# A change to a kernel

A Trainium2 kernel in raw Bass. Each change is traced through the code before it is run; then its result is given, and at the end why.

## The inputs

From the reference program:

~~~python
D_MODEL = 1024
BATCH = 1
SEQ = 1024
DEPTH = 2
DEC_BATCH = 8
DEC_SEQ = 8
PAST_LEN = 4096
PAGE_SIZE = 128
N_A = DEPTH // 2
N_B = DEPTH - N_A
CONV_W = 31
E_A = 2 * D_MODEL
HEAD_DIM = 64
N_HEADS = D_MODEL // HEAD_DIM
E_B = N_HEADS * HEAD_DIM
PLE_DIM = 256
Q_BLOCK = 128
F_BIAS_INIT = 3.0
EPS = 1e-6
kernel_name = 'yoco_conformer_fox_decode_step'
_drawn_inputs = setup_inputs
def setup_inputs(seed: int = 0) -> dict:
    key = jax.random.key(seed)
    ks = jax.random.split(key, 32)
    n_pages = PAST_LEN // PAGE_SIZE
    n_used = DEC_BATCH * n_pages
    n_pool = n_used + max(1, n_used // 4)
    f32 = jnp.float32
    def nrm(k, shape, scale):
        return jax.random.normal(k, shape, f32) * scale
    perm = jax.random.permutation(ks[0], n_pool)
    page_table = perm[:n_used].reshape(DEC_BATCH, n_pages).astype(jnp.int32)
    return {
        'x_prompt': nrm(ks[1], (BATCH, SEQ, D_MODEL), 1.0),
        'x_sample': nrm(ks[2], (DEC_BATCH, DEC_SEQ, D_MODEL), 1.0),
        'state_conv': nrm(ks[3], (N_A, DEC_BATCH, CONV_W - 1, E_A), 1.0),
        'cache_k': nrm(ks[4], (n_pool, PAGE_SIZE, N_HEADS, HEAD_DIM), 1.0),
        'cache_v': nrm(ks[5], (n_pool, PAGE_SIZE, N_HEADS, HEAD_DIM), 1.0),
        'cache_logf': jax.nn.log_sigmoid(F_BIAS_INIT + nrm(ks[6], (n_pool, PAGE_SIZE, N_HEADS), 1.0)),
        'page_table': page_table,
        'p_prompt': nrm(ks[7], (DEPTH, BATCH, SEQ, PLE_DIM), 1.0),
        'p_sample': nrm(ks[8], (DEPTH, DEC_BATCH, DEC_SEQ, PLE_DIM), 1.0),
        'a_norm': 1.0 + nrm(ks[9], (N_A, D_MODEL), 0.02),
        'a_w_in': nrm(ks[10], (N_A, D_MODEL, 3 * E_A), D_MODEL ** -0.5),
        'a_conv_w': nrm(ks[11], (N_A, CONV_W, E_A), CONV_W ** -0.5),
        'a_conv_b': nrm(ks[12], (N_A, E_A), 0.02),
        'a_ln_g': 1.0 + nrm(ks[13], (N_A, E_A), 0.02),
        'a_ln_b': nrm(ks[14], (N_A, E_A), 0.02),
        'a_w_out': nrm(ks[15], (N_A, E_A, D_MODEL), E_A ** -0.5),
        'kv_norm': 1.0 + nrm(ks[16], (D_MODEL,), 0.02),
        'kv_w': nrm(ks[17], (D_MODEL, 2 * E_B + N_HEADS), D_MODEL ** -0.5),
        'kv_k_norm': 1.0 + nrm(ks[18], (HEAD_DIM,), 0.02),
        'kv_f_bias': F_BIAS_INIT + nrm(ks[19], (N_HEADS,), 0.1),
        'b_norm': 1.0 + nrm(ks[20], (N_B, D_MODEL), 0.02),
        'b_w_q': nrm(ks[21], (N_B, D_MODEL, 2 * E_B), D_MODEL ** -0.5),
        'b_q_norm': 1.0 + nrm(ks[22], (N_B, HEAD_DIM), 0.02),
        'b_w_out': nrm(ks[23], (N_B, E_B, D_MODEL), E_B ** -0.5),
        'ple_w': nrm(ks[24], (DEPTH, PLE_DIM, D_MODEL), PLE_DIM ** -0.5),
        'ple_gate_w': nrm(ks[25], (DEPTH, D_MODEL, D_MODEL), D_MODEL ** -0.5),
    }
def setup_inputs(seed=0):
    import zlib
    import numpy as np
    out = dict(_drawn_inputs(seed))
    spreads = {}
    factors = {'cache_logf': 3.185,
     'a_conv_b': 4.768,
     'a_ln_g': 7.443,
     'a_ln_b': 8.0,
     'kv_norm': 2.84,
     'kv_k_norm': 2.833,
     'b_norm': 8.0,
     'b_q_norm': 8.0}
    for name, (base, spread) in spreads.items():
        noise = np.random.default_rng([zlib.crc32(name.encode()), seed]).standard_normal(out[name].shape)
        drawn = base * np.exp(spread * noise) if base else spread * noise
        out[name] = __import__('jax').numpy.asarray(drawn.astype(out[name].dtype))
    for name, factor in factors.items():
        out[name] = (out[name] * factor).astype(out[name].dtype)
    return out
~~~

## The kernel

This version passes the check below. Parts that the changes do not touch are left out, as marked.

~~~python
from contextlib import ExitStack
import concourse.bass as bass
from concourse import mybir
F32 = mybir.dt.float32
F32R = mybir.dt.float32r
BF16 = mybir.dt.bfloat16
I32 = mybir.dt.int32
ALU = mybir.AluOpType
ACT = mybir.ActivationFunctionType
AX_X = mybir.AxisListType.X
ds = bass.ds
P = 128
D = 1024
KD = D // P
SEQ = 1024
DB, DS = 8, 8
RS = DB * DS
# ... lines 18 to 23 left out
H, HD = 16, 64
PAIRS = H // 2
# ... lines 26 to 31 left out
NQ = SEQ // P
# ... lines 33 to 38 left out
U_CONV, U_OUT, U_PLE, U_K, U_V, U_F, U_Q, U_Z, U_TAIL = 0, 48, 64, 72, 80, 88, 89, 97, 105
# ... lines 40 to 42 left out
TILE = 4352
def atleast(eng, sem, value):
    if not isinstance(value, int) or value > 0:
        eng.wait_ge(sem, value)
def flat(ap):
    return ap.rearrange("p a n -> p (a n)")
def build(nc, xT, pT, wA, wO, wP, wB, wW, cw, est, cst, fcon, bcon, ck, cv, clf, ptab,
          yT, cpT, csT, kT, vR, lfT):
    zT = nc.dram_tensor("zT_scr", (NCH, P, R), F32, kind="Internal").ap()
    qT = nc.dram_tensor("qT_scr", (PAIRS, P, R), F32, kind="Internal").ap()
    gT = nc.dram_tensor("gT_scr", (PAIRS, P, R), F32, kind="Internal").ap()
    lfG = nc.dram_tensor("lfG_scr", (DB * H, PAST), F32, kind="Internal").ap()
# ... lines 55 to 60 stand in the diff
        class Map:
            def __init__(self, at):
                self.at = at
            def __call__(self, name, shape, dt=F32):
                n = 2 if dt == BF16 else 4
                for s in shape[1:]:
                    n *= s
                t = nc.alloc_sbuf_tensor_at(name, shape, dt, offset=self.at)
                self.at += (n + 31) // 32 * 32
                assert self.at <= sbuf_end, (name, self.at, sbuf_end)
                return t
        def sem(name):
            return ctx.enter_context(nc.semaphore(name))
        PS = ctx.enter_context(nc.psum_tensor("PS", [P, 8, 512], F32))
# ... lines 75 to 77 left out
        FCON = m("FCON", [P, 3, P])
        IDENT, ONES, BONES = FCON[:, 0, :], FCON[:, 1, :], FCON[:, 2, :]
# ... lines 80 to 89 left out
        HH = m("HH", [P, KD, R], F32R)
        HL = m("HL", [P, KD, R], F32R)
        at_c = m.at
        CC = m("CC", [P, NCH, R])
# ... lines 94 to 96 left out
        WL = [m(f"WL{s}", [P, SLOT], F32R) for s in range(2)]
# ... lines 98 to 118 left out
        PL = m("PL", [P, 2, R], F32R)
# ... lines 120 to 130 left out
        KN = m("KN", [P, R])
# ... lines 132 to 134 left out
        PB = [m(f"PB{s}", [P, 3, 512], BF16) for s in range(2)]
        assert m.at <= at_r
# ... lines 137 to 142 stand in the diff
        SMP = [m(f"SMP{s}", [P, 1]) for s in range(2)]
        RIP = [m(f"RIP{s}", [P, 1]) for s in range(2)]
# ... lines 145 to 147 left out
        QD = m("QD", [P, PAIRS, 32])
        OE = m("OE", [P, 2 * HD])
        assert m.at <= at_h
        m = Map(at_h)
        KV = [m(f"KV{s}", [P, GP, D]) for s in range(4)]
        PP = [m("PP0", [P, SEQ])]
        m = Map(at_c)
        SC = m("SC", [P, PAST + P])
        PT = [m(f"PT{s}", [P, SEQ]) for s in range(2)]
        PP.append(m("PP1", [P, SEQ]))
        OD = m("OD", [P, 4 * HD])
        assert m.at <= at_c + 7 * TILE
        m = Map(at_c + 7 * TILE)
        CB = m("CB", [96, PAST + RS], BF16)
# ... lines 162 to 183 stand in the diff
        WOF.append(Map(at_c)("WOF7", [P, D]))
        YS = Map(at_c + 7 * TILE)("YS", [RS, D])
        ZSM = Map(at_c + 8 * TILE)("ZSM", [P, PAIRS, RS])
        s_con, s_pt = sem("con_in"), sem("ptab_in")
        s_xin = [sem(f"xin{k}") for k in range(KD)]
        s_raw = [sem(f"raw_in{s}") for s in range(2)]
        s_hi, s_lo, s_unit = sem("whi"), sem("wlo"), sem("unit_done")
        s_sq0, s_st0, s_sd0, s_rc0 = sem("sq0"), sem("stat0"), sem("sd0"), sem("rstd0")
        s_t0, s_hh, s_h = sem("h_f32"), sem("h_hi"), sem("h_lo")
        s_est = [sem(f"est_in{s}") for s in range(2)]
        s_pad, s_u, s_zst, s_cst = (sem(x) for x in ("pad", "u", "z_out", "state_out"))
        s_prod, s_add, s_tap, s_c, s_csum = (sem(x) for x in ("prod", "add", "tap", "conv", "csum"))
        s_slot, s_eva = sem("slot_mm"), sem("slot_copied")
        s_mmu, s_mu, s_xc, s_sq1, s_var, s_sd1, s_rc1 = (
            sem(x) for x in ("mu_mm", "mu", "xc", "sq1", "var_mm", "sd1", "rstd1"))
        s_sqp = sem("sq1_pairs")
        s_t1, s_y1, s_m, s_mh, s_ml = (sem(x) for x in ("lnx", "lny", "m_f32", "m_hi", "m_lo"))
        s_z1 = [sem(f"z_in{s}") for s in range(2)]
        s_x1in, s_x1 = sem("x_in2"), sem("x1")
        s_xh, s_xl, s_prin, s_ph, s_pl = (sem(x) for x in ("x_hi", "x_lo", "p_in", "p_hi", "p_lo"))
        s_gate, s_sgp, s_t2, s_x2, s_sq2, s_ss2, s_st2, s_sd2, s_rc2 = (
            sem(x) for x in ("gate_mm", "gate_sig", "ple_prod", "x2", "sq2", "sumsq2", "stat2", "sd2", "rstd2"))
        s_g, s_gh, s_gl = sem("hkv_f32"), sem("hkv_hi"), sem("hkv_lo")
        s_kc, s_sq3, s_n, s_rs, s_rc, s_kn, s_kst = (
            sem(x) for x in ("kvq_copy", "sq3", "norm_mm", "norm_sd", "norm_rstd", "normed", "kq_out"))
        s_tr, s_vr, s_vst, s_zc = (sem(x) for x in ("v_transposed", "v_rows", "v_out", "z_silu"))
        s_gst = [sem(f"g_out{s}") for s in range(2)]
# ... lines 211 to 217 stand in the diff
        s_s, s_mx, s_nm, s_p, s_ri, s_pn, s_trp, s_ev, s_pv, s_o, s_ou, s_po = (
            sem(x) for x in ("scores", "row_max", "neg_max", "exp", "rinv", "probs", "p_transposed", "pt",
                             "pv", "o", "out_mm", "out_added"))
        s_dd, s_qn, s_sc, s_dmx, s_gmx, s_gm, s_ex, s_td, s_dv, s_rd, s_ridn, s_od, s_oe, s_oe2, s_to, s_os = (
            sem(x) for x in ("pages_used", "new_scores", "sc_copied", "group_max", "dec_max", "dec_neg_max", "dec_exp",
                             "d_transposed", "ptd", "dec_sum", "dec_rinv", "dec_o", "dec_o_heads", "dec_o_dup",
                             "dec_o_t", "dec_o_done"))
        s_zsm = sem("silu_z_in")
        s_wof, s_oz, s_ys, s_yc, s_yt, s_y = (
            sem(x) for x in ("wof_in", "oz", "ys_mm", "ys", "ys_t", "x3"))
        s_zero, s_braw, s_m4, s_end = sem("zero"), sem("braw_in"), sem("m4_in"), sem("y_out")
        block = ctx.enter_context(nc.Block())
        def paired(eng, n, body):
            for i in (0, 1):
                body(i, i, 0)
            with eng.Fori(1, n // 2 - 1) as i:
                body(2 * i, 0, i)
                body(2 * i + 1, 1, i)
            for i in (n - 2, n - 1):
                body(i, i % 2, i // 2)
        def at(t, i):
            return t[i] if isinstance(i, int) else t[ds(i, 1)].rearrange("x a b -> (x a) b")
# ... lines 240 to 255 left out
        SLOT_BANK = ((0, 1, 2), (3, 4, 0), (1, 2, 3))
# ... lines 257 to 261 left out
        order = (0, 7, 1, 6, 2, 5, 3, 4)
# ... lines 263 to 267 left out
        def started(b):
            return not (isinstance(b, int) and b == 0)
# ... lines 270 to 277 left out
        def _(sp):
            def raw(u, src, s, n=KD * P):
                atleast(sp, s_lo, u - 1)
                sp.dma_start(RAW[s][:, 0:n], src).then_inc(s_raw[s], 16)
# ... lines 282 to 332 left out
            def ple_loads(l, u0):
                with sp.Fori(0, KD // 2) as i:
                    for s in range(2):
                        raw(u0 + 2 * i + s, at(wP[l], 2 * i + s), (u0 + s) % 2, SLOT)
            ple_loads(0, U_PLE)
            for u in range(U_K, U_K + 2):
                raw(u, wB[u - U_K], u % 2)
# ... lines 340 to 349 stand in the diff
                    for kk in range(GP):
                        page = sp.value_load(PTAB[0:1, ds(NPG * b + GP * (t % NG) + kk, 1)], min_val=0,
# ... lines 352 to 354 left out
                        sp.dma_start(KV[t % 4][:, kk, :], at(ck if t < NG else cv, page)).then_inc(s_kv[t % 4], 16)
# ... lines 356 to 358 left out
            sp.wait_ge(s_ou, 16 * DB - 15)
# ... lines 360 to 364 left out
        def group(pe, st, s, xh, xl, nk, ready=None, first=True, last=True, off=0, base=0):
            for k in range(nk):
# ... lines 367 to 369 left out
                for r, (a, b) in enumerate(RCH):
# ... lines 371 to 373 left out
                    mm = pe.matmul(out, WL[s][:, kk], xh[:, k, a:b], start=False, stop=last and k == nk - 1)
            return mm
        def colsum(pe, st, src, first=True, last=True, w=None):
            for r, (a, b) in enumerate(RCH):
                mm = pe.matmul(bank(st, r)[:, 0:b - a], ONES if w is None else w, src[:, a:b], start=first, stop=last)
            return mm
        @block.tensor
        def _(pe):
# ... lines 382 to 385 left out
            def chunk(n, s, i):
                first = isinstance(n, int) and n == 0
                for kind in range(3):
                    w = (s + kind) % 2
                    pe.wait_ge(s_lo, 3 * n + kind + 1)
                    for r, (a, b) in enumerate(RCH):
# ... lines 392 to 396 left out
                        for k in range(KD):
# ... lines 398 to 402 left out
                            mm = pe.matmul(out, WL[w][:, kk], HH[:, k, a:b], start=False, stop=k == KD - 1)
# ... lines 404 to 493 left out
            def att_step(b, par, bh):
                real = not (isinstance(b, int) and b == DB)
                for t in range(16 if real else 1):
                    if real and t > NG:
                        decode_transpose(b, t - NG)
                    if real:
                        scores(b, t, par, bh)
                    if started(b) or t > 0:
                        prompt_transpose(b, t)
                    if t == 0 and started(b):
                        prompt_pv(b - 1, NQ - 1)
                    if real and t < NG:
                        decode_scores(b, t)
                    if t == 0 and started(b):
                        pe.wait_ge(s_oe2, b)
                        pe.wait_ge(s_ev, evacs(b, -1))
                        pe.transpose(PS[:, 6, 0:P], OE[:], IDENT).then_inc(s_to, 1)
                    if real and t > NG:
                        decode_pv(b, t)
                    if started(b) and real:
                        out_product(b, t, par, bh)
                    if real and t >= 2 and t % 2 == 0:
                        prompt_pv(b, t // 2 - 1)
                    if real and t == NG - 1:
                        new_scores(b)
                    if real and t == NG:
                        pe.wait_ge(s_ex, 9 * b + 1)
                        atleast(pe, s_os, b)
                        pe.wait_ge(s_ev, evacs(b, t - 1))
                        pe.transpose(PS[:, 6, 0:P], SC[:, PAST:PAST + P], IDENT).then_inc(s_td, 1)
                        decode_transpose(b, 0)
                        decode_pv(b, t)
# ... lines 526 to 533 stand in the diff
                    out = PS[:, 2 * hl + c, :]
                    pe.matmul(out[:, 0:e - a], BCON[0:96, B_SP + P * hl:B_SP + P * hl + P], CP[par][:, a:e],
                              start=True, stop=False)
# ... lines 537 to 544 stand in the diff
                pe.wait_ge(s_pn, 16 * b + t)
                nb = order[tp // 2] + 1
                for c in range((nb + 3) // 4):
# ... lines 548 to 557 left out
                    for k in range(4 * c, min(nb, 4 * c + 4)):
                        mm = pe.transpose(PS[:, 5 + c, P * (k % 4):P * (k % 4) + P],
                                          PP[tp % 2][:, P * k:P * k + P], IDENT)
                    mm.then_inc(s_trp, 1)
            def decode_scores(b, t):
# ... lines 563 to 570 left out
                for x in range(2):
                    for j in range(4):
                        p = 2 * j + x
                        mm = pe.matmul(PS[32 * j:32 * j + 32, 4, :], QD[:, p, :], KV[t % 4][:, :, P * p:P * p + P],
                                       start=False, stop=x == 1)
                mm.then_inc(s_dd, 1)
            def new_scores(b):
                pe.wait_ge(s_sc, 9 * b + NG)
                out = PS[:, 4, 0:RS]
                pe.matmul(out, BCON[0:96, B_SD:B_SD + P], CB[:, PAST:PAST + RS], start=True, stop=False)
                mn = slice(B_MN + RS * b, B_MN + RS * b + RS) if isinstance(b, int) else ds(B_MN + RS * b, RS)
                pe.matmul(out, BCON[:, B_ID:B_ID + P], BCON[:, mn], start=False, stop=False)
                for x in range(2):
                    for j in range(4):
                        p = 2 * j + x
                        mm = pe.matmul(PS[32 * j:32 * j + 32, 4, 0:RS], QD[:, p, :], KNW[:, p, :],
# ... lines 587 to 601 stand in the diff
                pe.wait_ge(s_dv, 9 * b + j + 1)
                pe.wait_ge(s_ev, evacs(b, NG + j - (2 if j else 1)))
                for kk in range(GP):
                    mm = pe.transpose(PS[:, 6, P * kk:P * kk + P], SC[:, 512 * j + P * kk:512 * j + P * kk + P], IDENT)
                mm.then_inc(s_td, 1)
            def decode_pv(b, t):
# ... lines 608 to 612 left out
                for kk in range(GP):
                    for g in range(4):
                        mm = pe.matmul(PS[32 * g:32 * g + 32, 4, 0:4 * HD], PTD[j % 2][:, kk, 32 * g:32 * g + 32],
# ... lines 616 to 621 left out
                mm.then_inc(s_dd, 1)
            def prompt_pv(b, i):
# ... lines 624 to 627 left out
                for k in range(order[i] + 1):
                    for hl in range(2):
                        mm = pe.matmul(PS[HD * hl:HD * hl + HD, 7, 0:P], VP[:, k, HD * hl:HD * hl + HD],
                                       PT[hl][:, P * k:P * k + P], start=k == 0, stop=k == order[i])
                mm.then_inc(s_pv, 1)
# ... lines 633 to 635 left out
            pe.wait_ge(s_zc, PAIRS)
            steps(pe, att_step)
# ... lines 638 to 650 stand in the diff
                pe.wait_ge(s_wof, 16 * PAIRS)
                for c in range(2):
                    mm = pe.matmul(PS[0:RS, c, :], OS[:, p, :], WOF[p][:, 512 * c:512 * c + 512], start=p == 0,
                                   stop=p == PAIRS - 1)
            mm.then_inc(s_ys, 1)
            pe.wait_ge(s_yc, 1)
            for k in range(KD):
                mm = pe.transpose(PS[:, 2, RS * k:RS * k + RS], YS[:, P * k:P * k + P], FCON[0:RS, 0, 0:RS])
            mm.then_inc(s_yt, 1)
# ... lines 660 to 662 left out
        def _(act):
            def hi(u, half_u, s, n=KD * P, conv=False):
# ... lines 665 to 685 left out
            def sigmoid_b(n, s, fills, r):
# ... lines 687 to 689 left out
                for dst, x, y, dec in u_place(UX[s], r):
                    src = PS[:, SLOT_BANK[0][r], x:y]
# ... lines 692 to 816 left out
            def h_hi(base):
                for k in range(KD):
                    act.wait_ge(s_g, base + k + 1)
                    act.activation(GH[:, k, :], (KN, SQ3)[k % 2][:], ACT.Copy).then_inc(s_gh, 1)
# ... lines 821 to 825 left out
            def norm(p, keys=True):
                act.wait_ge(s_n, p + 1)
                atleast(act, s_kn, p)
                scale, eps = (1.0 / HD, C_EPS) if keys else (1.0, C_EPQ)
# ... lines 830 to 832 left out
                g.then_inc(s_rs, 1)
            def square3(p, s, copies):
# ... lines 835 to 843 stand in the diff
                square3(m, s, m + 1)
            def v_unit(m, s, i):
# ... lines 846 to 851 stand in the diff
                if isinstance(m, int) and m == 0:
                    norm(PAIRS - 1)
            def q_unit(m, s, i):
                hi_next(U_Q, s, i)
                if isinstance(m, int) and m < 2:
# ... lines 857 to 862 stand in the diff
                square3(PAIRS + m, s, 2 * PAIRS + m + 1)
            def z_unit(m, s, i):
                if not (isinstance(m, int) and m == PAIRS - 1):
# ... lines 866 to 871 stand in the diff
                for r, (a, b) in enumerate(RCH):
                    g = act.activation(KC[s][:, a:b], bank(1 - s, r)[:, 0:b - a], ACT.Silu)
# ... lines 874 to 891 left out
            def att_step(b, par, bh):
                real = not (isinstance(b, int) and b == DB)
                for t in range(16 if real else 1):
                    item, hl = order[t // 2], t % 2
                    if real and t > NG:
                        decode_keys_first(b, t)
                    if t == NG:
                        act.wait_ge(s_qn, b + 1)
                        act.activation(SC[:, PAST:PAST + RS], PS[:, 4, 0:RS], ACT.Copy).then_inc(s_sc, 1)
                    if started(b) or t > 0:
                        tp = (t - 1) % 16
                        bb = b if t else b - 1
                        n = P * (order[tp // 2] + 1)
                        atleast(act, s_pv, NQ * bb + tp // 2)
                        for c in range((n + 511) // 512):
                            a, e = 512 * c, min(n, 512 * c + 512)
                            act.wait_ge(s_trp, evacs(bb, tp, c))
                            act.activation(PT[tp % 2][:, a:e], PS[:, 5 + c, 0:e - a], ACT.Copy).then_inc(s_ev, 1)
                    if not real:
                        continue
                    n = P * (item + 1)
                    act.wait_ge(s_nm, 16 * b + t + 1)
                    atleast(act, s_trp, evacs(b, t - 2) if started(b) or t > 1 else 0)
                    act.activation(PP[hl][:, 0:n], PS[:, 2 * hl:2 * hl + 2, :].rearrange("p a n -> p (a n)")[:, 0:n],
                                   ACT.Exp, bias=NMX[hl][:], accum_out=SMP[hl][:]).then_inc(s_p, 1)
                    if t < NG:
                        if isinstance(b, int) and b == t == 0:
                            for s in range(2):
                                act.wait_ge(s_gst[s], 16 * PAIRS // 2)
                        act.wait_ge(s_dd, 16 * b + t + 1)
                        atleast(act, s_td, 9 * b)
                        act.activation(SC[:, 512 * t:512 * t + 512], PS[:, 4, :], ACT.Copy).then_inc(s_sc, 1)
                        continue
                    j = t - NG
                    if j == 0:
                        act.wait_ge(s_gm, b + 1)
                        atleast(act, s_rd, b)
                        dec_exp(NG)
                        dec_exp(0)
                        act.wait_ge(s_td, 9 * b + 1)
                        atleast(act, s_dd, 16 * b)
                        act.activation(PTN[:], PS[0:RS, 6, 0:P], ACT.Copy).then_inc(s_dv, 1)
                    if j < NG - 1:
                        dec_exp(j + 1)
                    if j == 0:
                        decode_keys_first(b, t)
# ... lines 938 to 962 left out
        def _(pool):
            def lo(u, s, n=KD * P):
# ... lines 965 to 989 left out
            def csum(n):
                pool.wait_ge(s_c, n + 1)
                pool.wait_ge(s_csum, n + 1)
                src = tile(CC, n)
# ... lines 994 to 1025 left out
            def p_lo(l):
                for j in range(2):
                    pool.wait_ge(s_ph, 2 * l + j + 1)
                    pool.tensor_tensor(PL[:, j, :], PR[:, j, :], PH[:, j, :].bitcast(F32),
                                       ALU.subtract).then_inc(s_pl, 1)
            def ple(l, u0):
# ... lines 1032 to 1038 left out
                        add2(m - 1)
                paired(pool, KD, unit)
            lo(U_PLE, 0, SLOT)
# ... lines 1042 to 1050 stand in the diff
                pool.dma_start(vR[0:SEQ, cols].rearrange("(c p) n -> p c n", p=P), VR[:, 0:SEQ // P, :]).then_inc(s_vst, 16)
                pool.dma_start(vR[SEQ:R, cols], VR[0:RS, SEQ // P, :]).then_inc(s_vst, 16)
            def store_g(m, s):
                pool.wait_ge(s_zc, m + 1)
                pool.dma_start(at(gT, m), KC[s][:]).then_inc(s_gst[s], 16)
            def store_past(c, s):
# ... lines 1057 to 1068 stand in the diff
                    for hl in range(2):
                        dst = QD[HD * hl:HD * hl + HD, :, :].rearrange("p (j x) n -> p j x n", x=2)[
                            :, :, x, 16 * x + DS * hl:16 * x + DS * hl + DS]
                        src = qT.rearrange("(j x) p n -> p j x n", x=2)[HD * hl:HD * hl + HD, :, x, cols]
                        pool.dma_start(dst, src).then_inc(s_qd, 16)
                hs = slice(H * b, H * b + H) if isinstance(b, int) else ds(H * b, H)
                for x in range(3):
                    pool.dma_start(CB[32 * x:32 * x + H, 0:PAST], cPa[x, hs, :]).then_inc(s_cb, 16)
            def row(t, i, a, e):
                return t[i, :, a:e] if isinstance(i, int) else t[ds(i, 1), :, a:e].rearrange("x a b -> (x a) b")
            def load_vz(b):
                cols = slice(P * b, P * b + P) if isinstance(b, int) else ds(P * b, P)
                pool.dma_start(VP[:], vR[0:SEQ, cols].rearrange("(c p) n -> p c n", p=P)).then_inc(s_vp, 16)
                pool.dma_start(ZP[:], row(gT, b, 0, SEQ)).then_inc(s_zp, 16)
            def pads():
                for s in range(2):
                    pool.wait_ge(s_pst[s], 64)
                for s in range(2):
                    pool.memset(CP[s][:], 0.0).then_inc(s_pad2, 1)
# ... lines 1088 to 1094 left out
                pool.tensor_copy(BCON[:], BRAW[:]).then_inc(s_bcon, 1)
            def new_kv():
                pool.wait_ge(s_vst, 32 * PAIRS)
# ... lines 1098 to 1147 stand in the diff
            paired(pool, PAIRS, k_unit)
            paired(pool, PAIRS, v_unit)
            lo(U_Q, U_Q % 2)
            store_v(PAIRS - 1)
            store_past(PAIRS - 1, 1)
            paired(pool, PAIRS, q_unit)
            paired(pool, PAIRS, z_unit)
            store_g(PAIRS - 1, 1)
# ... lines 1156 to 1162 stand in the diff
                    load_vz(b)
# ... lines 1164 to 1177 stand in the diff
            pool.wait_ge(s_od, DB)
            for p in range(PAIRS):
                pool.dma_start(WOF[p][:], wW[p]).then_inc(s_wof, 16)
            p_lo(1)
            pool.wait_ge(s_ys, 1)
            lo(U_TAIL, U_TAIL % 2, SLOT)
            ple(1, U_TAIL)
        @block.vector
        def _(dve):
# ... lines 1187 to 1256 left out
            for k in range(KD):
                dve.wait_ge(s_xh, k + 1)
                dve.tensor_tensor(XL[:, k, :], X2[:, k, :], XH[:, k, :].bitcast(F32), ALU.subtract).then_inc(s_xl, 1)
# ... lines 1260 to 1263 left out
            def h_split(base, gain):
                for k in range(KD + 1):
# ... lines 1266 to 1270 left out
                    if k > 0:
                        dve.wait_ge(s_gh, base + k)
                        dve.tensor_tensor(GL[:, k - 1, :], (KN, SQ3)[(k - 1) % 2][:], GH[:, k - 1, :].bitcast(F32),
                                          ALU.subtract).then_inc(s_gl, 1)
            def norm(p, s, gain):
                dve.wait_ge(s_rs, p + 1)
# ... lines 1277 to 1282 stand in the diff
                dve.wait_ge(s_tr, m + 1)
                if isinstance(m, int) and m == 0:
                    dve.wait_ge(s_kn, PAIRS)
                else:
                    dve.wait_ge(s_vst, 32 * m)
                for c in range(2):
                    dve.tensor_copy(VR[:, 4 * c:4 * c + 4, :], PS[:, c, :].rearrange("p (c n) -> p c n", n=P))
                dve.tensor_copy(VR[0:RS, SEQ // P, :], PS[0:RS, 2, 0:P]).then_inc(s_vr, 1)
# ... lines 1291 to 1293 left out
            def past_sums():
# ... lines 1295 to 1297 left out
                dve.tensor_tensor_scan(CUM[:, 1:], LFP[:], LFP[:], CUM[:, 0:1], ALU.add, ALU.bypass).then_inc(s_cum, 1)
                dve.wait_ge(s_cum, 2)
# ... lines 1300 to 1305 stand in the diff
                    dve.wait_ge(s_vres, 1 + 4 * c + 2 * x)
                    dve.tensor_scalar(PB[s][:, x, :], v, 1.0, None, ALU.mult).then_inc(s_pb if x == 2 else s_vres, 1)
                    if x < 2:
                        dve.wait_ge(s_vres, 2 + 4 * c + 2 * x)
                        dve.tensor_tensor(v, v, PB[s][:, x, :], ALU.subtract).then_inc(s_vres, 1)
# ... lines 1311 to 1320 left out
            dve.wait_ge(s_unit, U_K - U_OUT)
# ... lines 1322 to 1327 left out
            dve.wait_ge(s_kst, 16 * PAIRS)
# ... lines 1329 to 1341 left out
            dve.tensor_tensor(E, E, S, ALU.mult).then_inc(s_f, 1)
            dve.wait_ge(s_f, 4)
# ... lines 1344 to 1349 stand in the diff
                dve.scalar_tensor_tensor(out=A, in0=A, scalar=1.0 / odd, in1=S, op0=ALU.add,
                                         op1=ALU.mult).then_inc(s_f, 1)
            dve.wait_ge(s_f, 12)
# ... lines 1353 to 1371 left out
            def att_step(b, par, bh):
                real = not (isinstance(b, int) and b == DB)
                for t in range(16 if real else 1):
                    item, hl = order[t // 2], t % 2
# ... lines 1376 to 1399 left out
                    if t == NG and real:
                        dve.wait_ge(s_sc, 9 * b + NG + 1)
                        dve.tensor_reduce(MXD[:, NG:NG + 1], SC[:, PAST:PAST + RS], AX_X, ALU.max).then_inc(s_dmx, 1)
# ... lines 1403 to 1407 left out
                    if real:
                        dve.wait_ge(s_p, 16 * b + t + 1)
                        atleast(dve, s_pn, 16 * b + t - 1)
                        dve.reciprocal(RIP[hl][:], SMP[hl][:]).then_inc(s_ri, 1)
                        dve.wait_ge(s_ri, 16 * b + t + 1)
                        dve.tensor_scalar(PP[hl][:, 0:n], PP[hl][:, 0:n], RIP[hl][:], None, ALU.mult).then_inc(s_pn, 1)
                    if t == 0 and started(b):
                        prompt_o(b - 1, NQ - 1, 1 - par)
                        dve.wait_ge(s_to, b)
                        cols = slice(DS * b - DS, DS * b) if isinstance(b, int) else ds(DS * b - DS, DS)
                        for x in range(2):
                            src = PS[HD * x:HD * x + HD, 6, 0:P].rearrange("p (j x q) -> p j x q", x=2, q=DS)[:, :, x, :]
# ... lines 1420 to 1426 stand in the diff
                        dve.tensor_tensor(x, PS[:, 5, :], x, ALU.add).then_inc(s_po, 1)
                    if not real:
                        continue
                    if t >= 2 and hl == 0:
                        prompt_o(b, t // 2 - 1, par)
# ... lines 1432 to 1435 left out
            def prompt_o(b, i, par):
                dve.wait_ge(s_pv, NQ * b + i + 1)
                if i == 0:
                    dve.wait_ge(s_zp, 16 * (b + 1))
                    if not (isinstance(b, int) and b < 2):
                        dve.wait_ge(s_ou, 16 * b - 16)
                c = slice(P * order[i], P * order[i] + P)
                dve.tensor_tensor(OP[par][:, c], PS[:, 7, 0:P], ZP[:, c], ALU.mult).then_inc(s_o, 1)
# ... lines 1444 to 1505 left out
    for part in range(3):
        bcon[32 * part + hq // DS, B_SD + hq] = 1
        for hl in range(2):
# ... lines 1509 to 1547 left out
~~~

## The check

Each version is built for the chip and then run in the instruction-level simulator with its race detector on. The run must end, and the outputs must be finite and agree with the reference within bounds. A version can fail by a data race, a semaphore race, a deadlock, NaN or inf, wrong values, a read of memory that it has not written, or a refusal by the build. The simulator fills memory that was never written with NaN and refuses most reads of bytes that still belong to an earlier tile.

## Change 1, to the kernel above

~~~diff
--- before.py
+++ after.py
@@ -55,6 +55,8 @@
     cPr = nc.dram_tensor("cPr_scr", (3, H, SEQ), BF16, kind="Internal").ap()
     cPa = nc.dram_tensor("cPa_scr", (3, DB * H, PAST), BF16, kind="Internal").ap()
     cNw = nc.dram_tensor("cNw_scr", (3, H, RS), BF16, kind="Internal").ap()
+    kX = nc.dram_tensor("kX_scr", (PAIRS, 2, P, SEQ), F32, kind="Internal").ap()
+    qX = nc.dram_tensor("qX_scr", (PAIRS, 2, P, SEQ), F32, kind="Internal").ap()
     with ExitStack() as ctx:
         sbuf_base = (nc.sbuf_base + 31) // 32 * 32
         sbuf_end = nc.sbuf_usable_end
@@ -137,6 +139,8 @@
         VR = Map(at_c + 3 * TILE)("VR", [P, R // P + 1, P])
         VRES = LFP
         FPB = Map(at_c + 3 * TILE)("FPB", [H, 3, R], BF16)
+        KNH = [Map(m.at - 2 * 3072)("KNH0", [P, SEQ], F32R)]
+        KNL = [Map(at_c + 6 * TILE)("KNL0", [P, SEQ], F32R)]
         m = Map(at_x + KD * R * 4)
         NMX = [m(f"NMX{s}", [P, 1]) for s in range(2)]
         MXP = [m(f"MXP{s}", [P, 1]) for s in range(2)]
@@ -162,22 +166,23 @@
         CP = [m(f"CP{s}", [96, SEQ], BF16) for s in range(2)]
         BCON = m("BCON", [P, B_BF], BF16)
         M4 = m("M4", [P, B_N - B_M4])
-        KNW = m("KNW", [P, PAIRS, RS])
         VNW = m("VNW", [RS, D])
         BRAW = Map(m.at)("BRAW", [P, B_BF])
-        KT = [m("KT0", [P, SEQ])]
-        QT = [m("QT0", [P, SEQ])]
-        VP = m("VP", [P, NQ, P])
+        KX = [m("KX0", [P, 2, SEQ], F32R)]
+        KNH.append(Map(m.at)("KNH1", [P, SEQ], F32R))
         ZP = m("ZP", [P, SEQ])
+        KNL.append(Map(m.at)("KNL1", [P, SEQ], F32R))
+        QI = [m(f"QI{s}", [P, 3, P], F32R) for s in range(4)]
         PTN = m("PTN", [RS, P])
         assert m.at <= at_r
         m = Map(at_r)
-        KT.append(m("KT1", [P, SEQ]))
-        QT.append(m("QT1", [P, SEQ]))
+        KX.append(m("KX1", [P, 2, SEQ], F32R))
         OP = [m(f"OP{s}", [P, SEQ]) for s in range(2)]
-        WOP = [m(f"WOP{s}", [P, D]) for s in range(2)]
+        WOP = m("WOP", [P, D])
         PTD = [m(f"PTD{s}", [P, GP, P]) for s in range(2)]
         OS = m("OS", [P, PAIRS, RS])
+        VP = m("VP", [P, NQ, P])
+        KNW = m("KNW", [P, PAIRS, RS])
         m = Map(at_c + 9 * TILE)
         WOF = [m(f"WOF{p}", [P, D]) for p in range(PAIRS - 1)]
         assert m.at <= at_r
@@ -211,7 +216,9 @@
         s_fl, s_f, s_fe, s_fst = (sem(x) for x in ("fl", "logf_step", "logf_exp", "logf_out"))
         s_lfg, s_lfp, s_cum, s_pb, s_vres = (sem(x) for x in ("past_logf_gathered", "past_logf_in", "past_cum", "past_parts", "past_residual"))
         s_pst = [sem(f"past_out{s}") for s in range(2)]
-        s_q, s_wo = [sem(f"kq_in{s}") for s in range(2)], [sem(f"wo_in{s}") for s in range(2)]
+        s_q, s_wo = [sem(f"keys_in{s}") for s in range(2)], [sem(f"wo_in{s}") for s in range(2)]
+        s_qi = [sem(f"queries_in{s}") for s in range(4)]
+        s_knh, s_knl, s_kx = sem("normed_hi"), sem("normed_lo"), sem("parts_out")
         s_kv = [sem(f"pages_in{s}") for s in range(4)]
         s_pad2, s_bcon, s_knw, s_qd, s_cb, s_vp, s_zp = (
             sem(x) for x in ("pads", "bias_con", "new_kv_in", "qd_in", "cb_in", "v_in", "z_in"))
@@ -340,10 +347,31 @@
             sp.wait_ge(s_lfg, 16 * NPG * DB)
             sp.wait_ge(s_sd2, 1)
             sp.dma_start(LFP[:], lfG).then_inc(s_lfp, 16)
-            with sp.Fori(1, 16) as i:
-                for s in range(2):
-                    raw(U_K + 2 * i + s, at(wB, 2 * i + s), s)
-            raw(U_TAIL - 1, wB[U_TAIL - 1 - U_K], 0)
+            def store_normed(p, dst):
+                sp.wait_ge(s_kn, p + 1)
+                sp.dma_start(dst, KN[:]).then_inc(s_kst, 16)
+            def store_key_parts(p):
+                sp.wait_ge(s_knh, p + 1)
+                sp.dma_start(kX[p, 0, 0:HD], KNH[0][0:HD, :].bitcast(F32)).then_inc(s_kx, 16)
+                sp.dma_start(kX[p, 1, HD:P], KNH[0][HD:P, :].bitcast(F32)).then_inc(s_kx, 16)
+                sp.wait_ge(s_knl, p + 1)
+                sp.dma_start(kX[p, 0, HD:P], KNL[0][0:HD, :].bitcast(F32)).then_inc(s_kx, 16)
+                sp.dma_start(kX[p, 1, 0:HD], KNL[0][HD:P, :].bitcast(F32)).then_inc(s_kx, 16)
+            def store_query_parts(p):
+                sp.wait_ge(s_knh, PAIRS + p + 1)
+                sp.dma_start(qX[p, 0], KNH[1][:].bitcast(F32)).then_inc(s_kx, 16)
+                sp.wait_ge(s_knl, PAIRS + p + 1)
+                sp.dma_start(qX[p, 1], KNL[1][:].bitcast(F32)).then_inc(s_kx, 16)
+            for u in range(U_K + 2, U_TAIL):
+                raw(u, wB[u - U_K], u % 2)
+                if U_K + 5 <= u < U_K + 5 + PAIRS:
+                    store_normed(u - U_K - 5, kT[u - U_K - 5])
+                if U_Q + 5 <= u < U_Q + 5 + PAIRS:
+                    store_normed(PAIRS + u - U_Q - 5, qT[u - U_Q - 5])
+                if U_K + 5 <= u < U_K + 5 + PAIRS:
+                    store_key_parts(u - U_K - 5)
+                if U_Q + 5 <= u < U_Q + 5 + PAIRS:
+                    store_query_parts(u - U_Q - 5)
             sp.wait_ge(s_unit, U_TAIL - U_OUT)
             def pages(b):
                 for t in range(16):
@@ -526,8 +554,11 @@
             def scores(b, t, par, bh):
                 item, hl = order[t // 2], t % 2
                 n = P * (item + 1)
+                queries = QI[t // 2 % 4]
                 if t == 0:
-                    pe.wait_ge(s_q[par], 80 * (bh + 1))
+                    pe.wait_ge(s_q[par], 64 * (bh + 1))
+                if hl == 0:
+                    pe.wait_ge(s_qi[t // 2 % 4], 96 * b + 48 * (t // 8 + 1))
                 atleast(pe, s_p, 16 * b + t - 1)
                 for c in range((n + 511) // 512):
                     a, e = 512 * c, min(n, 512 * c + 512)
@@ -537,8 +568,9 @@
                     if e == n:
                         pe.matmul(out[:, n - P - a:n - a], BCON[:, B_ID:B_ID + P], BCON[:, B_MD:B_MD + P],
                                   start=False, stop=False)
-                    mm = pe.matmul(out[:, 0:e - a], QT[par][HD * hl:HD * hl + HD, P * item:P * item + P],
-                                   KT[par][HD * hl:HD * hl + HD, a:e], start=False, stop=True)
+                    pe.matmul(out[:, 0:e - a], queries[:, hl, :], KX[par][:, hl, a:e], start=False, stop=False)
+                    mm = pe.matmul(out[:, 0:e - a], queries[HD * hl:HD * hl + HD, 2, :],
+                                   KX[par][HD * hl:HD * hl + HD, hl, a:e], start=False, stop=True)
                 mm.then_inc(s_s, 1)
             def prompt_transpose(b, t):
                 tp = (t - 1) % 16
@@ -587,15 +619,16 @@
                                        start=False, stop=x == 1)
                 mm.then_inc(s_qn, 1)
             def out_product(b, t, par, bh):
-                half, mo = t // 8, t % 8
+                half, mo = t % 2, t // 2
                 pe.wait_ge(s_ev, evacs(b, t - 1, 0))
                 atleast(pe, s_po, 16 * b - 16 + t)
+                if t % 8 == 0:
+                    pe.wait_ge(s_wo[t // 8], 16 * b)
                 if t == 0:
-                    pe.wait_ge(s_wo[1 - par], 16 * (bh + par))
                     pe.wait_ge(s_o, NQ * b - 1)
-                if t == 8:
+                if t == 1:
                     pe.wait_ge(s_o, NQ * b)
-                pe.matmul(PS[:, 5, :], WOP[1 - par][:, P * mo:P * mo + P],
+                pe.matmul(PS[:, 5, :], WOP[:, P * mo:P * mo + P],
                           OP[1 - par][:, 512 * half:512 * half + 512], start=True, stop=True).then_inc(s_ou, 1)
             def decode_transpose(b, j):
                 pe.wait_ge(s_ex, 9 * b + j + 2)
@@ -638,13 +671,16 @@
             for u in range(2 * KD):
                 if u == 0:
                     pe.wait_ge(s_o, NQ * DB)
-                    pe.wait_ge(s_wo[1], 16 * DB // 2)
+                    pe.wait_ge(s_wo[0], 16 * DB)
+                if u == KD:
+                    pe.wait_ge(s_wo[1], 16 * DB)
+                if u == 0:
                     pe.wait_ge(s_od, DB)
                     pe.wait_ge(s_os, DB)
                     pe.wait_ge(s_po, 16 * (DB - 1))
                 if u >= 4:
                     pe.wait_ge(s_po, 16 * (DB - 1) + u - 3)
-                pe.matmul(PS[:, 3 + u % 4, :], WOP[1][:, P * (u // 2):P * (u // 2) + P],
+                pe.matmul(PS[:, 3 + u % 4, :], WOP[:, P * (u // 2):P * (u // 2) + P],
                           OP[1][:, 512 * (u % 2):512 * (u % 2) + 512], start=True, stop=True).then_inc(s_ou, 1)
             pe.wait_ge(s_oz, 1)
             for p in range(PAIRS):
@@ -835,9 +871,19 @@
                 atleast(act, s_n, p)
                 act.wait_ge(s_kc, copies)
                 act.activation(SQ3[:], KC[s][:], ACT.Square).then_inc(s_sq3, 1)
+            def parts_hi(p, phase):
+                act.wait_ge(s_kn, p + 1)
+                if phase == 0:
+                    atleast(act, s_kx, 64 * p)
+                else:
+                    act.wait_ge(s_kx, 64 * PAIRS + 32 * (p - PAIRS))
+                atleast(act, s_knl, p)
+                act.activation(KNH[phase][:], KN[:, 0:SEQ], ACT.Copy).then_inc(s_knh, 1)
             def k_unit(m, s, i):
                 hi_next(U_K, s, i)
                 atleast(act, s_kn, m - 1)
+                if not (isinstance(m, int) and m < 2):
+                    parts_hi(m - 2, 0)
                 copy_out(U_K + m, s)
                 if not (isinstance(m, int) and m == 0):
                     norm(m - 1)
@@ -846,6 +892,7 @@
                 hi_next(U_V, s, i)
                 if isinstance(m, int) and m < 2:
                     act.wait_ge(s_kn, PAIRS - 1 + m)
+                    parts_hi(PAIRS - 2 + m, 0)
                 else:
                     act.wait_ge(s_tr, m - 1)
                 copy_out(U_V + m, s)
@@ -857,6 +904,7 @@
                     act.wait_ge(s_tr, PAIRS - 1 + m)
                 else:
                     act.wait_ge(s_kn, PAIRS + m - 1)
+                    parts_hi(PAIRS + m - 2, 1)
                 copy_out(U_Q + m, s)
                 if not (isinstance(m, int) and m == 0):
                     norm(PAIRS + m - 1, keys=False)
@@ -866,6 +914,7 @@
                     hi_next(U_Z, s, i)
                 if isinstance(m, int) and m < 2:
                     act.wait_ge(s_kn, 2 * PAIRS - 1 + m)
+                    parts_hi(2 * PAIRS - 2 + m, 1)
                 else:
                     act.wait_ge(s_gst[s], 16 * i)
                 act.wait_ge(s_unit, U_Z + m + 1 - U_OUT)
@@ -1042,9 +1091,6 @@
             p_lo(0)
             ple(0, U_PLE)
             add2(KD - 1)
-            def store_kn(p, dst):
-                pool.wait_ge(s_kn, p + 1)
-                pool.dma_start(dst, KN[:]).then_inc(s_kst, 16)
             def store_v(m):
                 cols = slice(m * P, m * P + P) if isinstance(m, int) else ds(m * P, P)
                 pool.wait_ge(s_vr, m + 1)
@@ -1057,12 +1103,23 @@
                 cols = slice(c * 512, c * 512 + 512) if isinstance(c, int) else ds(c * 512, 512)
                 pool.wait_ge(s_pb, c + 1)
                 pool.dma_start(cPa[:, :, cols].rearrange("x h n -> h x n"), PB[s][:]).then_inc(s_pst[s], 16)
-            def load_kq(b, par):
-                pool.dma_start(KT[par][:], row(kT, b, 0, SEQ)).then_inc(s_q[par], 16)
-                pool.dma_start(QT[par][:], row(qT, b, 0, SEQ)).then_inc(s_q[par], 16)
+            def load_keys(b, par):
+                src = kX[b] if isinstance(b, int) else kX[ds(b, 1)].rearrange("x h p n -> (x h) p n")
+                pool.dma_start(KX[par][:].bitcast(F32), src.rearrange("h p n -> p h n")).then_inc(s_q[par], 16)
+                load_bias(b, par)
+            def load_bias(b, par):
                 hs = slice(2 * b, 2 * b + 2) if isinstance(b, int) else ds(2 * b, 2)
                 for x in range(3):
                     pool.dma_start(CP[par][32 * x:32 * x + 2, :], cPr[x, hs, :]).then_inc(s_q[par], 16)
+            def load_queries(b, i):
+                cols = slice(P * order[i], P * order[i] + P)
+                hi, lo = [qX[b, x, :, cols] if isinstance(b, int) else
+                          qX[ds(b, 1), x, :, cols].rearrange("x p n -> (x p) n") for x in range(2)]
+                dst = QI[i % 4]
+                for half in range(2):
+                    pool.dma_start(dst[HD * half:HD * half + HD, 0:2, :].bitcast(F32),
+                                   hi.rearrange("(h d) n -> d h n", d=HD)).then_inc(s_qi[i % 4], 16)
+                pool.dma_start(dst[:, 2, :].bitcast(F32), lo).then_inc(s_qi[i % 4], 16)
             def load_qc(b):
                 cols = slice(SEQ + DS * b, SEQ + DS * b + DS) if isinstance(b, int) else ds(SEQ + DS * b, DS)
                 for x in range(2):
@@ -1098,50 +1155,57 @@
                 pool.dma_start(KNW[:], kT[:, :, SEQ:R].rearrange("a p n -> p a n")).then_inc(s_knw, 16)
                 pool.dma_start(VNW[:], vR[SEQ:R, :]).then_inc(s_knw, 16)
             def queries():
+                forget_out()
+                pool.wait_ge(s_fst, 48)
                 pool.wait_ge(s_kst, 32 * PAIRS)
                 pool.wait_ge(s_bcon, 1)
                 pool.wait_ge(s_pad2, 4)
-                pool.dma_start(KT[0][:], kT[0, :, 0:SEQ]).then_inc(s_q[0], 16)
-                pool.dma_start(QT[0][:], qT[0, :, 0:SEQ]).then_inc(s_q[0], 16)
+                pool.wait_ge(s_kx, 96 * PAIRS)
                 load_qc(0)
+                load_keys(0, 0)
+                for x in range(4):
+                    load_queries(0, x)
             def forget_out():
                 pool.wait_ge(s_f, F_STEPS)
                 pool.dma_start(lfT, FL[0:H, :]).then_inc(s_fst, 16)
                 pool.dma_start(cPr.rearrange("x h n -> h x n"), FPB[:, :, 0:SEQ]).then_inc(s_fst, 16)
                 pool.dma_start(cNw.rearrange("x h n -> h x n"), FPB[:, :, SEQ:R]).then_inc(s_fst, 16)
             def biases():
-                pool.wait_ge(s_fst, 48)
-                for x in range(3):
-                    pool.dma_start(CP[0][32 * x:32 * x + 2, :], cPr[x, 0:2, :]).then_inc(s_q[0], 16)
                 for x in range(3):
                     pool.dma_start(CB[32 * x:32 * x + H, PAST:PAST + RS], cNw[x]).then_inc(s_cb, 16)
-                pool.wait_ge(s_gst[0], 64)
-                load_vz(0)
             q_work = {0: pads, 1: pads_cb, 6: constants, 7: new_kv}
-            z_work = {1: queries, 6: forget_out, 7: biases}
+            z_work = {6: queries, 7: biases}
+            def parts_lo(p, phase):
+                pool.wait_ge(s_knh, p + 1)
+                if phase == 0:
+                    atleast(pool, s_kx, 64 * p)
+                else:
+                    pool.wait_ge(s_kx, 64 * PAIRS + 32 * (p - PAIRS))
+                pool.tensor_tensor(KNL[phase][:], KN[:, 0:SEQ], KNH[phase][:].bitcast(F32),
+                                   ALU.subtract).then_inc(s_knl, 1)
             def k_unit(m, s, i):
                 lo_next(U_K, s, i)
-                if not (isinstance(m, int) and m == 0):
-                    store_kn(m - 1, at(kT, m - 1))
+                if not (isinstance(m, int) and m < 2):
+                    parts_lo(m - 2, 0)
             def v_unit(m, s, i):
                 lo_next(U_V, s, i)
-                if isinstance(m, int) and m == 0:
-                    store_kn(PAIRS - 1, kT[PAIRS - 1])
-                else:
+                if isinstance(m, int) and m < 2:
+                    parts_lo(PAIRS - 2 + m, 0)
+                if not (isinstance(m, int) and m == 0):
                     store_v(m - 1)
                     store_past(m - 1, 1 - s)
             def q_unit(m, s, i):
                 lo_next(U_Q, s, i)
-                if not (isinstance(m, int) and m == 0):
-                    store_kn(PAIRS + m - 1, at(qT, m - 1))
+                if not (isinstance(m, int) and m < 2):
+                    parts_lo(PAIRS + m - 2, 1)
                 if isinstance(m, int) and m in q_work:
                     q_work[m]()
             def z_unit(m, s, i):
                 if not (isinstance(m, int) and m == PAIRS - 1):
                     lo_next(U_Z, s, i)
-                if isinstance(m, int) and m == 0:
-                    store_kn(2 * PAIRS - 1, qT[PAIRS - 1])
-                else:
+                if isinstance(m, int) and m < 2:
+                    parts_lo(2 * PAIRS - 2 + m, 1)
+                if not (isinstance(m, int) and m == 0):
                     store_g(m - 1, 1 - s)
                 if isinstance(m, int) and m in z_work:
                     z_work[m]()
@@ -1156,7 +1220,12 @@
             pool.wait_ge(s_unit, U_TAIL - U_OUT)
             for s in range(2):
                 pool.wait_ge(s_gst[s], 16 * PAIRS // 2)
+            load_vz(0)
             pool.memset(SC[:, PAST + RS:], 0.0).then_inc(s_pad2, 1)
+            def load_wo(b, part):
+                half = slice(4 * P * part, 4 * P * part + 4 * P)
+                src = wW[b, :, half] if isinstance(b, int) else wW[ds(b, 1), :, half].rearrange("x a n -> (x a) n")
+                pool.dma_start(WOP[:, half], src).then_inc(s_wo[part], 16)
             def att_step(b, par, bh):
                 if started(b):
                     pool.wait_ge(s_o, NQ * b)
@@ -1164,14 +1233,26 @@
                 last = isinstance(b, int) and b == DB - 1
                 if not last:
                     atleast(pool, s_s, 16 * b)
-                    load_kq(b + 1, 1 - par)
-                if started(b) and not (isinstance(b, int) and b == 1):
-                    pool.wait_ge(s_ou, 16 * b - 16)
-                pool.dma_start(WOP[par][:], at(wW, b)).then_inc(s_wo[par], 16)
+                    load_keys(b + 1, 1 - par)
+                if started(b):
+                    atleast(pool, s_ou, 16 * b - 16)
+                    load_wo(b - 1, 1)
+                for x in range(4, 8):
+                    pool.wait_ge(s_s, 16 * b + 2 * x - 6)
+                    load_queries(b, x)
+                if started(b):
+                    pool.wait_ge(s_ou, 16 * b - 8)
+                load_wo(b, 0)
                 if not last:
                     pool.wait_ge(s_qn, b + 1)
                     load_qc(b + 1)
-            paired(pool, DB, att_step)
+                    for x in range(4):
+                        pool.wait_ge(s_s, 16 * b + 2 * x + 10)
+                        load_queries(b + 1, x)
+            for b in range(DB):
+                att_step(b, b % 2, b // 2)
+            pool.wait_ge(s_ou, 16 * DB - 16)
+            load_wo(DB - 1, 1)
             pool.wait_ge(s_qn, DB)
             pool.dma_start(ZSM[:], gT[:, :, SEQ:R].rearrange("a p n -> p a n")).then_inc(s_zsm, 16)
             pool.wait_ge(s_o, NQ * DB)
@@ -1277,6 +1358,7 @@
                 dve.reciprocal(RS3[:], RS3[:]).then_inc(s_rc, 1)
                 dve.wait_ge(s_rc, p + 1)
                 atleast(dve, s_kst, 16 * p)
+                atleast(dve, s_knl, p)
                 dve.scalar_tensor_tensor(out=KN[:], in0=KC[s][:], scalar=CST[:, gain:gain + 1], in1=RS3[:],
                                          op0=ALU.mult, op1=ALU.mult).then_inc(s_kn, 1)
             def rows_first(m):
@@ -1300,6 +1382,8 @@
                 dve.tensor_scalar(VRES[:], CUM[:, 1:], CUM[:, PAST:], -1.0, ALU.subtract, ALU.mult).then_inc(s_vres, 1)
             def past_parts(c, s, i):
                 v = VRES[:, c * 512:(c + 1) * 512] if isinstance(c, int) else VRES[:, ds(c * 512, 512)]
+                if isinstance(c, int) and c == 0:
+                    dve.wait_ge(s_kx, 64 * PAIRS)
                 if not (isinstance(c, int) and c < 2):
                     dve.wait_ge(s_pst[s], 16 * i)
                 for x in range(3):
@@ -1344,6 +1428,7 @@
             dve.tensor_tensor(S, E, E, ALU.mult).then_inc(s_f, 1)
             dve.wait_ge(s_f, 5)
             dve.wait_ge(s_kst, 32 * PAIRS)
+            dve.wait_ge(s_knl, 2 * PAIRS)
             dve.tensor_scalar(A, S, 1.0 / 15, 0.0, ALU.mult, ALU.add).then_inc(s_f, 1)
             for j, odd in enumerate((13, 11, 9, 7, 5, 3)):
                 dve.wait_ge(s_f, 6 + j)
@@ -1420,7 +1505,7 @@
                             o = dve.tensor_copy(OS[HD * x:HD * x + HD, :, cols], src)
                         o.then_inc(s_os, 1)
                     if started(b) and real:
-                        half, mo = t // 8, t % 8
+                        half, mo = t % 2, t // 2
                         dve.wait_ge(s_ou, 16 * b - 16 + t + 1)
                         atleast(dve, s_po, 16 * b - 32 + t + 1 if not (isinstance(b, int) and b == 1) else 0)
                         x = X2[:, mo, 512 * half:512 * half + 512]
~~~

### Trace

1. Hunks in order.
- Two DRAM scratches, kX and qX.
- KNH0 on the last 6144 bytes of the unit map (PB0/PB1), KNL0 at `at_c + 6 * TILE`.
- Attention maps: KX0, QI0..3, KNH1 on ZP, KNL1 on QI; KX1, one WOP, VP and KNW above `at_r`.
- Semaphores s_qi[4], s_knh, s_knl, s_kx.
- SP: weight loop unrolled, plus KN stores and part stores.
- PE: scores in float32r parts; out_product indexed by `t % 2, t // 2`; tail waits.
- ACT: parts_hi. Pool: parts_lo, new loads, `queries` moved to z_unit 6, load_wo, static attention loop. DVE: waits on s_knl and s_kx, new X2 index.

2. Space. Below `at_r` the map loses KNW 2048, KT0+QT0 8192 and VP 4096, and gains KX0 8192 and QI 4*1536 = 6144. Net 0, so `assert m.at <= at_r` holds as before. Above `at_r` it loses one WOP (4096) and gains VP 4096 and KNW 2048: 30720 becomes 32768. The distance to `sbuf_end` depends on lines left out, so no total can be formed.

3. Do the split scores give q·k? kX[p,0] holds head 0 hi on partitions 0..63 and lo on 64..127; kX[p,1] holds lo on 0..63 and hi on 64..127 for head 1. `hi.rearrange("(h d) n -> d h n", d=HD)` goes to both partition halves, so `queries[:, hl, :]` is head hl's hi part twice. The first matmul gives qhi·khi + qhi·klo. The second takes slot 2 (lo) on rows 64*hl against KX rows 64*hl of plane hl, which are khi. Only lo·lo is dropped. All QI and KX bytes are filled. KNH/KNL are written as F32R by ACT and Pool, as XH and XL are; the DMAs copy the bits unchanged.

4. Can a part buffer be overwritten early? KN for p waits `atleast(dve, s_kst, 16 * p)` and `atleast(dve, s_knl, p)`. The s_knl increment p follows s_knh p, so ACT's read, Pool's read and the store are all covered. KNH: ACT waits s_kx 64*p and s_knl p. Pool's own wait on s_kx 64*p comes after s_knh p+1, hence after ACT has already seen 64*p; the two DMAs SP then issues cannot satisfy it in place of earlier ones. Phase 1 uses 512 + 32*(p-8), consistent with two DMAs per pair.

5. Does the SP order hang? For p = 3: the store sits at u = U_K+8, after raw's wait s_lo u-1 = U_K+7, which is lo of unit U_K+6, in Pool's k_unit 5 before its parts_lo(3). ACT's k_unit 5 does that hi first, then parts_hi(3), which needs s_kn 4 and s_kx 192 (store_key_parts(2), at u = U_K+7). DVE's KN 3 needs s_kst 48, store 2 at U_K+7, needing lo of U_K+5. All earlier. Last key pair: p = 7 at u = U_K+12 needs lo of U_V+2 in v_unit 1, then parts_lo(7) in that unit before store_past(0). The DVE wait s_kx 512 therefore completes ahead of what Pool next needs. Query pair 15 at u = U_Q+12 = 101 needs lo of 99, in z_unit 1, and z_unit 1 makes part 15. `queries` in z_unit 6 waits s_kx 96*8 = 768 = 8*64 + 8*32. No cycle.

6. Aliases. KNH0 under PB: past_parts(0) waits s_kx 512, so the KNH0 stores have landed. KNH1 from q_unit 2: parts_hi(8) waits s_kn 9, behind DVE's norm(8), which follows past_parts on that engine as far as printed. KNL1 is written by Pool after `pads` waited s_pst 64 on both slots. ZP and QI overwrite KNH1/KNL1 only after s_kx 768. KX0 over BRAW waits s_bcon. KNL0's neighbours at 6*TILE in the unit map are left out.

7. Removed waits. Old `biases` held `s_fst, 48` and the s_gst wait before load_vz(0). Now `queries` runs forget_out and waits s_fst 48 before load_bias reads cPr; biases runs one unit later and reads cNw, covered too. load_vz(0) follows both s_gst waits and s_unit 57, so VP may sit on weight bytes. Pool's own kT stores went to SP; new_kv in q_unit 7 reads kT, and parts_lo(13) there follows s_knh 14, s_kn 14, hence DVE's s_kst 16*13 = 208, past all eight key stores. Ordered.

8. QI counts: 3 DMAs, 48 per load, two loads per slot per step. PE at t = 0 waits 96*b+48, at t = 8 96*b+96. Pool reloads x = 4 after s_s 16*b+2 (t = 0,1 done) and x = 7 after 16*b+8; next step's x = 0 after 16*b+10 and x = 3 after 16*b+16. Each matches the last reader. Keys: four DMAs give 64, matching `64 * (bh + 1)`; KX[1-par] is refilled after s_s 16*b.

9. WOP, one buffer. Columns 0..511 serve t = 0..7, 512..1023 t = 8..15. load_wo(b,0) follows s_ou 16*b-8; load_wo(b-1,1) follows 16*b-16. For b = 1: part 1 of pair 0 is free at once, and part 0 of pair 1 waits s_ou 8. PE waits s_wo[0] 16*b at t = 0 and s_wo[1] 16*b at t = 8; tail 128 each, the second at u = 8 where mo becomes 4. Pool order: load_wo(b-1,1) precedes the QI waits, and s_ou 16*b-8 needs only t = 7, whose QI loads are in. No cycle.

10. Half order: `order` finishes items 0..3 by i = 6, so s_o 8*b-1 suffices for half 0, and t = 1 waits 8*b for half 1. DVE reaches prompt_o(b-1, 7) in its t = 0 without needing PE's t = 1 product. DVE's X2 index uses the same `t % 2, t // 2`, so the s_po wait of the previous step names the same tile.

11. New positions against the tail: OP and KX1 keep their offsets. lo(U_TAIL) on Pool waits s_ys, after OS is read. ACT's tail hi wait is left out.

12. Riskiest access: KNH/KNL in borrowed bytes, closed by `dve.wait_ge(s_kx, 64 * PAIRS)` and `pool.wait_ge(s_kx, 96 * PAIRS)`. What remains open is 2048 bytes above `at_r` and the unseen neighbours of KNL0. The printed lines show no fault; the forecast is a pass.

Verdict before the run: it passes the check (chance of passing: 77 in 100).

### Result

The version passed the check. It also gave the right result on a Trainium2 chip.

## Why change 1 passed

A near version failed with a data race:

~~~text
RaceCondition: Single-core race (core 0)
WRITE(KN_102) without proper synchronization with prior op READ(KN_102) which is Pool instruction #368, but this WRITE is only synchronized with Pool instructions through #367.
Prior Instruction I-15538 :  PL TensorTensor wait:S[parts_out]>=736 out=[dt.float32r@KNL1_147_set:[[1024, 128], [1, 1024]]] in=[dt.float32@KN_102_set:[[1088, 128], [1, 1024]], dt.float32@KNH1_145_set:[[1024, 128], [1, 1024]]] op=AluOpType.subtract  update:S[normed_lo]++1
[cut]
~~~

From that version to this one:

~~~diff
--- before.py
+++ after.py
@@ -1429,4 +1429,5 @@
             dve.wait_ge(s_f, 5)
             dve.wait_ge(s_kst, 32 * PAIRS)
+            dve.wait_ge(s_knl, 2 * PAIRS)
             dve.tensor_scalar(A, S, 1.0 / 15, 0.0, ALU.mult, ALU.add).then_inc(s_f, 1)
             for j, odd in enumerate((13, 11, 9, 7, 5, 3)):
~~~

The easiest place to break is the reuse of KN once the pair loop ends. In that loop its contents used to leave only through the store counted by `s_kst`. Now ACT's `parts_hi` and Pool's `parts_lo` read it too. `atleast(dve, s_knl, p)` in DVE's `norm` protects those reads against the next pair, but pair 15 has no next pair. The line that keeps it right is `dve.wait_ge(s_knl, 2 * PAIRS)`, before `dve.tensor_scalar(A, S, 1.0 / 15, ...)`.

The near version lacked only that line. Its message names Pool's last subtract: `parts_out` 736 is 64 * 8 + 32 * 7, so p = 15, reading KN into KNL1. The writer is cut from the message; it is likely this write to A, which would lie in KN by a definition left out. `dve.wait_ge(s_kst, 32 * PAIRS)`, 256 for 16 stores, shows that the stores have read KN, not that pair 15's part readers have. The old kernel had no part readers there, so that wait was enough.

With the line, s_knl at 16 covers Pool's last read. It also covers ACT's, because `parts_lo` first waits `s_knh, p + 1`. The rule, from the message, is that a write must be ordered after every earlier reader of the same bytes.

The trace in hindsight. The forecast was right. Step 4 came nearest: it covered KN's three readers, but only against the next pair's write. The write to A after pair 15 was never examined; the added s_knl wait before it appears only in step 1's list. Step 12 named KNH/KNL in borrowed bytes as the riskiest access, whereas the near version broke on KN itself.

No step's conclusion proved false here, though step 3's likeness is loose: the printed XL is written by DVE, and PL is the part that Pool writes. Recounted: 32768 bytes above `at_r`, s_kx 768, 96 per step on each query semaphore, 128 in the tail.

Step 5 rested on `lo_next` and `hi_next`, step 6 on KNL0's unseen neighbours and step 11 on ACT's tail wait. The pass settles the 2048 added bytes and, for the checker, those neighbours; the correct chip run agrees.

To carry over. When a change gives a staging buffer new readers on other engines, check that every later write to its bytes, including an alias used after the loop, is ordered after each new reader (one wait can cover several, as the s_knl wait does here); here a wait on the old store's semaphore does not cover them.
